# A change to a kernel

A Trainium2 kernel in Tile. Each change is traced through the code before it is run; then its result is given, and at the end why.

## The reference

~~~python
import math
import jax, jax.numpy as jnp
from jax import lax
import numpy as np
D_MODEL = 2048
BATCH = 1
SEQ = 512
DEPTH = 1
N_META = 16
BLOCK_Q = 128
SB_HEADS = 8
SB_HEAD_DIM = 128
SB_WIDTH = SB_HEADS * SB_HEAD_DIM
DIFF_HEADS = 8
DIFF_QK_DIM = 64
DIFF_V_DIM = 2 * DIFF_QK_DIM
DIFF_QK_WIDTH = DIFF_HEADS * 2 * DIFF_QK_DIM
DIFF_WIDTH = DIFF_HEADS * DIFF_V_DIM
MIX_WIDTH = SB_WIDTH + DIFF_WIDTH
IN_SIZES = (SB_WIDTH, SB_WIDTH, SB_WIDTH, SB_WIDTH,
            DIFF_QK_WIDTH, DIFF_QK_WIDTH, DIFF_WIDTH, DIFF_WIDTH)
IN_WIDTH = 4 * SB_WIDTH + 2 * DIFF_QK_WIDTH + 2 * DIFF_WIDTH
ROPE_THETA = 500000.0
ROT_DIM = DIFF_QK_DIM // 4
RMS_EPS = 1e-6
SUBLN_EPS = 1e-5
kernel_name = "hybrid_stickbreak_diffattn_layer"
def rms_norm(x, w, eps=RMS_EPS):
    xf = x.astype(jnp.float32)
    y = xf * lax.rsqrt(jnp.mean(xf * xf, axis=-1, keepdims=True) + eps)
    return (y * w.astype(jnp.float32)).astype(x.dtype)
def lambda_init_for(layer):
    return 0.8 - 0.6 * math.exp(-0.3 * layer)
def partial_rope(x, cos, sin):
    half = ROT_DIM // 2
    c = cos[None, :, None, None, :]
    s = sin[None, :, None, None, :]
    x1 = x[..., :half]
    x2 = x[..., half:ROT_DIM]
    return jnp.concatenate([x1 * c - x2 * s, x2 * c + x1 * s, x[..., ROT_DIM:]], axis=-1)
def stick_breaking_block(q, k, v, q_pos, k_pos):
    z = jnp.einsum('bhqd,bhkd->bhqk', q, k) / math.sqrt(q.shape[-1])
    mask = k_pos[None, :] < q_pos[:, None]
    log_beta = jax.nn.log_sigmoid(z)
    log_keep = jnp.where(mask, jax.nn.log_sigmoid(-z), 0.0)
    tail = lax.cumsum(log_keep, axis=3, reverse=True) - log_keep
    a = jnp.where(mask, jnp.exp(log_beta + tail), 0.0)
    return jnp.einsum('bhqk,bhkd->bhqd', a, v)
def diff_attention_block(q, k, v, lam, q_pos, k_pos):
    s = jnp.einsum('bhcqd,bhckd->bhcqk', q, k) / math.sqrt(q.shape[-1])
    mask = k_pos[None, :] <= q_pos[:, None]
    p = jax.nn.softmax(jnp.where(mask, s, -jnp.inf), axis=-1)
    w = p[:, :, 0] - lam * p[:, :, 1]
    return jnp.einsum('bhqk,bhkd->bhqd', w, v)
def setup_inputs(seed: int = 0) -> dict:
    key = jax.random.key(seed)
    ks = jax.random.split(key, 13)
    f32 = jnp.float32
    x = jax.random.normal(ks[0], (BATCH, SEQ, D_MODEL), f32)
    meta = jax.random.normal(ks[1], (N_META, D_MODEL), f32)
    norm_w = 1.0 + 0.02 * jax.random.normal(ks[2], (DEPTH, D_MODEL), f32)
    w_in = jax.random.normal(ks[3], (DEPTH, D_MODEL, IN_WIDTH), f32) * D_MODEL ** -0.5
    q_norm_w = 1.0 + 0.02 * jax.random.normal(ks[4], (DEPTH, DIFF_QK_DIM), f32)
    k_norm_w = 1.0 + 0.02 * jax.random.normal(ks[5], (DEPTH, DIFF_QK_DIM), f32)
    lambda_q1 = 0.1 * jax.random.normal(ks[6], (DEPTH, DIFF_QK_DIM), f32)
    lambda_k1 = 0.1 * jax.random.normal(ks[7], (DEPTH, DIFF_QK_DIM), f32)
    lambda_q2 = 0.1 * jax.random.normal(ks[8], (DEPTH, DIFF_QK_DIM), f32)
    lambda_k2 = 0.1 * jax.random.normal(ks[9], (DEPTH, DIFF_QK_DIM), f32)
    subln_w = 1.0 + 0.02 * jax.random.normal(ks[10], (DEPTH, DIFF_V_DIM), f32)
    w_out = jax.random.normal(ks[11], (DEPTH, MIX_WIDTH, D_MODEL), f32) * MIX_WIDTH ** -0.5
    return {"x": x, "meta": meta, "norm_w": norm_w, "w_in": w_in,
            "q_norm_w": q_norm_w, "k_norm_w": k_norm_w,
            "lambda_q1": lambda_q1, "lambda_k1": lambda_k1,
            "lambda_q2": lambda_q2, "lambda_k2": lambda_k2,
            "subln_w": subln_w, "w_out": w_out}
def reference(x, meta, norm_w, w_in, q_norm_w, k_norm_w, lambda_q1, lambda_k1,
              lambda_q2, lambda_k2, subln_w, w_out):
    f32 = jnp.float32
    b, seq = x.shape[0], x.shape[1]
    h = jnp.concatenate(
        [jnp.broadcast_to(meta[None].astype(x.dtype), (b, N_META, D_MODEL)), x], axis=1)
    t_all = h.shape[1]
    pos = jnp.arange(t_all, dtype=f32)
    inv_freq = ROPE_THETA ** (-jnp.arange(0, ROT_DIM, 2, dtype=f32) / ROT_DIM)
    ang = pos[:, None] * inv_freq[None, :]
    cos, sin = jnp.cos(ang), jnp.sin(ang)
    split_at = list(np.cumsum(IN_SIZES)[:-1])
    real_blocks = [(N_META + i * BLOCK_Q, N_META + (i + 1) * BLOCK_Q)
                   for i in range(seq // BLOCK_Q)]
    for l in range(DEPTH):
        last = l == DEPTH - 1
        q_start = N_META if last else 0
        blocks = ([] if last else [(0, N_META)]) + real_blocks
        lam_init = lambda_init_for(l)
        u = rms_norm(h, norm_w[l])
        proj = jnp.einsum('btd,de->bte', u, w_in[l])
        sb_q, sb_k, sb_v, sb_g, df_q, df_k, df_v, df_g = jnp.split(proj, split_at, axis=-1)
        def heads(t, n, d):
            return t.reshape(b, t.shape[1], n, d).transpose(0, 2, 1, 3).astype(f32)
        sbq = heads(sb_q[:, q_start:], SB_HEADS, SB_HEAD_DIM)
        sbk = heads(sb_k, SB_HEADS, SB_HEAD_DIM)
        sbv = heads(sb_v, SB_HEADS, SB_HEAD_DIM)
        dq = df_q.reshape(b, t_all, DIFF_HEADS, 2, DIFF_QK_DIM).astype(f32)
        dk = df_k.reshape(b, t_all, DIFF_HEADS, 2, DIFF_QK_DIM).astype(f32)
        dq = partial_rope(rms_norm(dq, q_norm_w[l]), cos, sin).transpose(0, 2, 3, 1, 4)
        dk = partial_rope(rms_norm(dk, k_norm_w[l]), cos, sin).transpose(0, 2, 3, 1, 4)
        dq = dq[:, :, :, q_start:]
        dv = heads(df_v, DIFF_HEADS, DIFF_V_DIM)
        lam = (jnp.exp(jnp.sum(lambda_q1[l].astype(f32) * lambda_k1[l].astype(f32)))
               - jnp.exp(jnp.sum(lambda_q2[l].astype(f32) * lambda_k2[l].astype(f32)))
               + lam_init)
        sb_outs, df_outs = [], []
        for (a, e) in blocks:
            q_pos = jnp.arange(a, e)
            k_pos = jnp.arange(e)
            qa, qe = a - q_start, e - q_start
            sb_outs.append(stick_breaking_block(
                sbq[:, :, qa:qe], sbk[:, :, :e], sbv[:, :, :e], q_pos, k_pos))
            df_outs.append(diff_attention_block(
                dq[:, :, :, qa:qe], dk[:, :, :, :e], dv[:, :, :e], lam, q_pos, k_pos))
        t_q = t_all - q_start
        sb_o = jnp.concatenate(sb_outs, axis=2).transpose(0, 2, 1, 3).reshape(b, t_q, SB_WIDTH)
        df_o = jnp.concatenate(df_outs, axis=2).transpose(0, 2, 1, 3)
        df_o = (rms_norm(df_o, subln_w[l], SUBLN_EPS) * (1.0 - lam_init)).reshape(b, t_q, DIFF_WIDTH)
        mixed = jnp.concatenate(
            [sb_o * jax.nn.silu(sb_g[:, q_start:].astype(f32)),
             df_o * jax.nn.silu(df_g[:, q_start:].astype(f32))], axis=-1).astype(h.dtype)
        y = jnp.einsum('bte,ed->btd', mixed, w_out[l])
        h = jnp.concatenate([h[:, :q_start], h[:, q_start:] + y], axis=1)
    return h[:, N_META:]
_drawn_inputs = setup_inputs
def setup_inputs(seed=0):
    import zlib
    import numpy as np
    out = dict(_drawn_inputs(seed))
    spreads = {}
    factors = {'norm_w': 3.761,
     'q_norm_w': 8.0,
     'k_norm_w': 8.0,
     'lambda_q1': 6.971,
     'lambda_k2': 8.0,
     'subln_w': 22.897}
    for name, (base, spread) in spreads.items():
        noise = np.random.default_rng([zlib.crc32(name.encode()), seed]).standard_normal(out[name].shape)
        drawn = base * np.exp(spread * noise) if base else spread * noise
        out[name] = __import__('jax').numpy.asarray(drawn.astype(out[name].dtype))
    for name, factor in factors.items():
        out[name] = (out[name] * factor).astype(out[name].dtype)
    return out
~~~

## The kernel

This version passes the check below. Parts that the changes do not touch are left out, as marked.

~~~python
import math
from contextlib import ExitStack
import numpy as np
import concourse.bacc as bacc
import concourse.bass as bass
import concourse.tile as tile
from concourse import mybir
from concourse.bass_utils import run_bass_kernel_spmd
F32 = mybir.dt.float32
F32R = mybir.dt.float32r
BF16 = mybir.dt.bfloat16
AF = mybir.ActivationFunctionType
ALU = mybir.AluOpType
AX = mybir.AxisListType
P = 128
META = 16
SEQ = 512
T = META + SEQ
QH = SEQ // 2
MH = META // 2
TH = QH + MH
KT = 16
NH = 8
NB = SEQ // P
NKB = 5
H = 7
F = 2 * H
PACE = 0.27
NP = KT - F
UNITS = (slice(0, 4), slice(4, H))
EPS = 1e-6
SUB_EPS = 1e-5
NEG = -1.0e30
SB_SCALE = 1.0 / math.sqrt(128.0)
DF_SCALE = 1.0 / 8.0
LAM_INIT = 0.8 - 0.6 * math.exp(-0.3 * 0)
C_ID, C_MSB, C_MDF, C_BLK, C_ONE = 0, 128, 256, 384, 512
C_COS = 640
C_SIN = C_COS + T
C_COL = C_SIN + T
C_N = C_COL + 8
M_NW, M_QW, M_KW, M_SW, M_LAM = 0, 16, 17, 18, 19
# ... lines 43 to 50 stand in the diff
        o += [("d_kv", h, 40 + h, 48 + h), ("d_qg", h, 32 + h, 56 + h)]
        o += [("s_kv", h, 8 + h, 16 + h), ("s_qg", h, h, 24 + h)]
    return o
def out_pairs():
    return [("o", 2 * i, 2 * i, 2 * i + 1) for i in range(8)]
def mix_order():
    return [e for h in range(NH) for e in (8 + h, h)]
def build(nc, tc, ctx, hT, win, wpl, xT, prm, cst, out):
    V, S, G, PE = nc.vector, nc.scalar, nc.gpsimd, nc.tensor
    hp = tc.high_priority
    cp = ctx.enter_context(tc.tile_pool(name="cp", bufs=1))
    up = ctx.enter_context(tc.tile_pool(name="up", bufs=1))
    wp = ctx.enter_context(tc.tile_pool(name="wp", bufs=1))
    ap_ = ctx.enter_context(tc.tile_pool(name="ap", bufs=1))
    ww = ctx.enter_context(tc.tile_pool(name="ww", bufs=1))
    sp = ctx.enter_context(tc.tile_pool(name="sp", bufs=1))
    pp = ctx.enter_context(tc.tile_pool(name="pp", bufs=2, space=bass.MemoryType.PSUM))
    dp = ctx.enter_context(tc.tile_pool(name="dp", bufs=1, space=bass.MemoryType.DRAM))
    def ps_at(name):
        return pp.tile([P, 1024], F32, tag="at", name=name)
    def ps_pj(name):
        return pp.tile([P, 512], F32, tag="pj", name=name, bufs=4)
    def st_tile(name):
        return ww.tile([P, T], F32, tag="st", name=name, bufs=5)
    def w1_tile(name, dt=F32):
        return ww.tile([P, T], dt, tag="w1", name=name, bufs=2)
    def w3_tile(name, dt=F32):
        return ww.tile([P, T], dt, tag="w3", name=name, bufs=1)
    def sh_tile(name):
        return ww.tile([P, T], F32, tag="sh", name=name)
    half = lambda t: t.rearrange("p (c n) -> p c n", c=2)
    def place(t, c, q):
        return [(t[:, META + c * QH:META + (c + 1) * QH], slice(0, QH))] + (
            [] if q else [(t[:, c * MH:(c + 1) * MH], slice(QH, TH))])
    half_ps = lambda t: t.rearrange("p (c n) -> p c n", c=2)[:, :, :TH]
    def split(hi, lo, src):
        S.activation(hi, src, AF.Copy)
        V.tensor_tensor(lo, src, hi.bitcast(F32), op=ALU.subtract)
    nc.scalar.preload_act_table_set("natural_log_exp_and_others")
    pr = cp.tile([P, M_LAM], F32, name="pr")
    nc.scalar.dma_start(pr, prm[:, :M_LAM])
    plan = pairs() + out_pairs()
# ... lines 93 to 99 stand in the diff
            nc.sync.dma_start(t, wpl[s])
        else:
            t = wp.tile([P, H, P], F32, tag="wr", name=f"wr{s}{which}", bufs=4)
            nc.sync.dma_start(t, win[s, QUADS.index(which)])
        raw[s, which] = t
    def w_loads(s):
        for which in (*QUADS, "pl") if s < len(plan) else ():
            w_load(s, which)
    def w_split(src, nm):
        n = src.shape[1]
        hi = wp.tile([P, 4, P], F32R, tag="wh", name=nm + "_h", bufs=5)[:, :n]
# ... lines 111 to 118 stand in the diff
            E = {"s1": G, "s2": G, "s4": V, "s3": V}[which] if s == 0 else G
            with hp(offset=600):
                E.tensor_tensor(raw[s, o][:, u], raw[s, x][:, u], raw[s, y][:, u], op=op)
    def w_prep(s, which, u=None, summed=False):
        for v in UNITS if u is None else (UNITS[u],):
            if which == "pl":
                v = slice(0, 2 * NP)
            elif not summed:
                w_sum(s, which, v)
            src = raw[s, SUMS[which][0] if which in SUMS else which]
            with hp(offset=600):
                wops.setdefault((s, which), []).append((v, *w_split(src[:, v], f"w{s}{which}{v.start}")))
            if which == "pl":
# ... lines 132 to 140 stand in the diff
    us = {k: tuple(up.tile([P, T], F32R, name=f"u{x}{k}") for x in "hl") for k in range(F, KT)}
    ut = [tuple(up.tile([P, 7, TH], F32R, name=f"ut{x}{k}") for x in "hl") for k in range(H)]
    def operands(k, x, y, n, E):
        hl = [t[:, :, :n] for t in ut[k]]
        xs, ys = half(x), half(y)
        split(*(t[:, B11] for t in hl), xs[:, 0])
        split(*(t[:, B21:B22 + 1] for t in hl), ys)
        for o, p, q in ((xs[:, 0], xs[:, 1], xs[:, 0]), (xs[:, 1], ys[:, 1], xs[:, 1]),
                        (ys[:, 1], ys[:, 1], xs[:, 0]), (ys[:, 0], ys[:, 0], ys[:, 1])):
            E.tensor_tensor(o, p, q, op=ALU.subtract)
        split(*(t[:, T1:T3 + 1] for t in hl), xs)
        split(*(t[:, T4:T2 + 1] for t in hl), ys)
    nw = lambda k: pr[:, M_NW + k:M_NW + k + 1]
    ones_in = ap_.tile([P, P], F32, tag="ath0", name="ones_in")
    V.memset(ones_in, 1.0 / 2048.0)
    cos_t = cp.tile([P, T], F32, name="cos_t")
    sin_t = cp.tile([P, T], F32, name="sin_t")
    rstd = cp.tile([P, T], F32, name="rstd")
    ps = ps_at("ps_ms")
    msv = half_ps(ps)
    hts = []
    for pool, tag, n in ((ww, "st", 5), (ww, "w1", 2), (ww, "w3", 1), (ww, "sh", 1), (sp, "vh", 1), (sp, "vl", 1)):
        hts += [pool.tile([P, T], F32, tag=tag, name=f"h_{tag}{j}", bufs=n) for j in range(n)]
    for pool, tag in ((sp, "sdk"), (ap_, "a")):
        t = pool.tile([P, 3, T], F32, tag=tag, name="h_" + tag)
        hts += [t[:, j] for j in range(3)]
    order_h = [k + j for k in range(H) for j in (0, H)] + list(range(F, KT))
    ht = dict(zip(order_h, hts))
    def h_load(k):
        nc.sync.dma_start(ht[k], hT[k])
    for j, k in enumerate(order_h):
        h_load(k)
        if j in (3, 5, 6, 7, 15):
            w_load(0, (*QUADS, "pl")[(3, 5, 6, 7, 15).index(j)])
    for j, k in enumerate(order_h):
        t = (cos_t, sin_t, rstd)[j % 3]
        if j in ():
            G.tensor_tensor(t, ht[k], ht[k], op=ALU.mult)
        else:
            S.activation(t, ht[k], AF.Square)
        for c in range(2):
            PE.matmul(msv[:, c], ones_in, t[:, c * TH:(c + 1) * TH], start=(j == 0), stop=(j == KT - 1))
        if k >= F:
            hi, lo = us[k]
            S.activation(hi, ht[k], AF.Copy, scale=nw(k))
            V.scalar_tensor_tensor(lo, ht[k], nw(k), hi.bitcast(F32), op0=ALU.mult, op1=ALU.subtract)
            continue
        V.tensor_scalar(ht[k], ht[k], nw(k), None, op0=ALU.mult)
# ... lines 189 to 198 stand in the diff
    nc.sync.dma_start(cols, cst[:, C_COL:C_COL + 8])
    nc.sync.dma_start(cos_t, cst[:, C_COS:C_COS + T])
    nc.sync.dma_start(sin_t, cst[:, C_SIN:C_SIN + T])
    blk64, e0, one128 = cols[:, 0:2], cols[:, 2:3], cols[:, 4:6]
    stage = st_tile("stage")[:, :512]
    nc.sync.dma_start(stage, cst[:, P:640])
    idb = cp.tile([P, P], BF16, name="idb")
    V.tensor_copy(idb, ident)
    msb = cp.tile([P, P], BF16, name="msb")
    V.tensor_copy(msb, stage[:, C_MSB - P:C_MSB])
    mdf = cp.tile([P, P], BF16, name="mdf")
    V.tensor_copy(mdf, stage[:, C_MDF - P:C_MDF])
    ones = cp.tile([P, 8], F32, name="ones")
    one = [ones[:, j:j + 1] for j in range(4)].pop
    ones_t = one()
    V.memset(ones_t, 1.0)
    mhalf = cp.tile([P, 2 * NKB], F32, name="mhalf")
    V.memset(mhalf, -0.5)
    t = w1_tile("rin_t")
    ms = w3_tile("rin_ms")
    for c in range(2):
        for dst, sl in place(ms, c, False):
            V.tensor_scalar(dst, msv[:, c, sl], EPS, None, op0=ALU.add)
    S.activation(t, ms, AF.Ln)
    S.activation(rstd, t, AF.Exp, scale=-0.5)
    G.tensor_tensor(t, rstd, rstd, op=ALU.mult)
    V.tensor_tensor(t, ms, t, op=ALU.mult)
    V.tensor_scalar(t, t, -0.5, 1.5, op0=ALU.mult, op1=ALU.add)
# ... lines 227 to 234 left out
    ps = ps_at("ps_rq")
# ... lines 236 to 245 left out
    V.tensor_tensor(rq2, rq, rq, op=ALU.mult)
    V.tensor_tensor(rk2, rk, rk, op=ALU.mult)
    nlam = one()
    lt = st_tile("lt")
    nc.sync.dma_start(lt[:, 128:384], prm[:, M_LAM:])
    lv = lt[:, 128:384].rearrange("p (a b d) -> p a b d", a=2, b=2)
    lt = lt[:, :128].rearrange("p (a d) -> p a d", a=2)
    ld = ones[:, 4:6]
    le = ones[:, 6:8]
    V.tensor_tensor(lt, lv[:, :, 0, :], lv[:, :, 1, :], op=ALU.mult)
    V.tensor_reduce(ld, lt, axis=AX.X, op=ALU.add)
    S.activation(le, ld, AF.Exp)
    V.tensor_tensor(nlam, le[:, 1:2], le[:, 0:1], op=ALU.subtract)
    V.tensor_scalar(nlam, nlam, -LAM_INIT, None, op0=ALU.add)
    qw8 = one()
    V.tensor_scalar(qw8, pr[:, M_QW:M_QW + 1], DF_SCALE, None, op0=ALU.mult)
    kw = pr[:, M_KW:M_KW + 1]
    sw8 = one()
    V.tensor_scalar(sw8, pr[:, M_SW:M_SW + 1], 1.0 - LAM_INIT, None, op0=ALU.mult)
    ops = {"s": us, "t": ut}
    def mm(o, w, u, start, stop, more=False):
        PE.matmul(o, w[0], u[0], start=start, stop=False, skip_group_check=more)
        PE.matmul(o, w[0], u[1], start=False, stop=False, skip_group_check=more)
        PE.matmul(o, w[1], u[0], start=False, stop=stop, skip_group_check=more)
    def product(o, ws, b, start=True, stop=True, more=False, u=None):
        m = o.shape[1]
        for v, *w in ws if u is None else (ws[u],):
# ... lines 273 to 348 stand in the diff
    G.memset(a_all, 0.0)
    a_t = [a_all[:, at_off[i]:at_off[i] + P * (i + 2)] for i in range(NB)]
    def v_tiles(raw_v, nm):
        G.tensor_tensor(raw_v, raw_v, rstd, op=ALU.mult)
        pt = ps_at(nm + "_pt")
        for b in range(NKB):
            m = min(P, T - b * P)
            PE.transpose(pt[:m, b * P:(b + 1) * P], raw_v[:, b * P:b * P + m], ident)
        vh = sp.tile([P, NKB, P], F32R, tag="vh", name=nm + "_vh")
        vl = sp.tile([P, NKB, P], F32R, tag="vl", name=nm + "_vl")
        pv = pt[:, :NKB * P].rearrange("p (b n) -> p b n", b=NKB)
        split(vh[:, :4], vl[:, :4], pv[:, :4])
        split(vh[:META, 4], vl[:META, 4], pv[:META, 4])
        return vh, vl
    def gate(g, nm, w_tile):
        gf = g[:, META:]
        G.tensor_tensor(gf, gf, rstd[:, META:], op=ALU.mult)
        sg = w_tile(nm + "_sg")[:, :SEQ]
        S.activation(sg, gf, AF.Sigmoid)
        G.tensor_tensor(gf, gf, sg, op=ALU.mult)
        return gf
    def s_views(ps, i):
        n = META + P * (i + 1)
        if n <= 512:
            return n, ps[:, :n], [(ps[:, :max(n, 256)], slice(0, max(n, 256)))], ps[:, n - P:n]
        v = half_ps(ps)
# ... lines 375 to 381 stand in the diff
            at = [ps_at(f"{nm}_at{j}") for j in range(2)]
        def turned(b):
            i0 = max(b - 1, 0)
            if last:
                pt = (at[0][:, :SEQ], at[1][:, :SEQ], at[1][:, SEQ:])[b % 3]
            else:
                pt = ps_at(f"{nm}_at{b}")[:, :SEQ]
            kk = P if b < 4 else META
            for i in range(i0, NB):
                PE.transpose(pt[:kk, i * P:(i + 1) * P], a_t[i][:, b * P:b * P + kk], ident)
            q0 = starts[b]
            h, l = (ap_.tile([P, SEQ - starts[b % 2]], F32R, tag=f"at{x}{b % 2}",
                             name=f"{nm}_a{x}{b}")[:kk, :SEQ - q0] for x in "hl")
            d = max(i0 * P, q0)
            split(h[:, d - q0:], l[:, d - q0:], pt[:kk, d:])
            if d > q0:
                for t in (h, l):
                    G.memset(t[:, :d - q0].bitcast(F32), 0.0)
            ops.append((b, kk, h, l))
        turned(0)
        yield 1.3
        turned(1)
        yield 1.3
        po = at[0][:, SEQ:] if last else ps_pj(nm + "_o")
        for n in range(NKB):
            b, kk, h, l = ops[n]
            qs = slice(starts[b], SEQ)
            for n_, (x, y) in enumerate(((vh, h), (vh, l), (vl, h))):
                PE.matmul(po[:, qs], x[:kk, b], y[:kk], start=(b == 0 and n_ == 0),
# ... lines 411 to 418 stand in the diff
    def mixed(e, gs):
        if e in order[-2:]:
            hi, lo = us[order.index(e)]
            split(half(hi)[:, :, :QH], half(lo)[:, :, :QH], half(gs))
        else:
            nc.sync.dma_start(mixed_d[e], gs)
    def sb_keys(hd, rk_, kst):
        nm = f"sb{hd}"
        yield 0.5
        G.tensor_tensor(rk_, rk_, rstd, op=ALU.mult)
        sk = sp.tile([P, 2, T], F32R, tag="sdk", name=nm + "_sk")
        split(sk[:, 0], sk[:, 1], rk_)
        kst.append(sk)
    def sb_head(hd, kst, rv, rq_, rg):
        nm = f"sb{hd}"
        sk = kst[0]
        kh, kl = sk[:, 0], sk[:, 1]
        qh, ql = (sp.tile([P, SEQ], F32R, tag=f"dq{j}", name=f"{nm}_q{j}") for j in range(2))
        split(qh, ql, rq_[:, META:])
        yield 2
        for i in range(NB):
            n, view, spans, diag = s_views(ps_at(f"{nm}_s{i}"), i)
            qs = slice(i * P, (i + 1) * P)
            for j, (o, cs) in enumerate(spans):
                PE.matmul(o, qh[:, qs], kh[:, cs], start=True, stop=False)
                if j == len(spans) - 1:
                    PE.matmul(diag, idb, msb, start=False, stop=False)
                PE.matmul(o, qh[:, qs], kl[:, cs], start=False, stop=False)
                PE.matmul(o, ql[:, qs], kh[:, cs], start=False, stop=True)
            keep = w1_tile(f"{nm}_k{i}")[:, :n]
            beta = w3_tile(f"{nm}_b{i}")[:, :n]
            S.activation(sview(keep, i), view, AF.Sigmoid, scale=nrqs[:, i:i + 1])
            S.activation(sview(beta, i), view, AF.Sigmoid, scale=rqs[:, i:i + 1])
            run = sh_tile(f"{nm}_r{i}")[:, :n]
            V.tensor_tensor_scan(run[:, ::-1], keep[:, ::-1], ones_t.to_broadcast([P, n]), 1.0,
                                 op0=ALU.mult, op1=ALU.mult)
            V.tensor_tensor(a_t[i][:, :n - 1], beta[:, :n - 1], run[:, 1:], op=ALU.mult)
            V.memset(a_t[i][:, n - 1:n], 0.0)
# ... lines 457 to 467 stand in the diff
        mixed(hd, gs)
        yield 1
    lo_half, hi_half = slice(0, 64), slice(64, 128)
    halves = (lo_half, hi_half)
    def rope(x, ts, nm):
        n = ts.stop - ts.start
        sh = sh_tile(nm + "_sh")[:, :n]
        V.stream_shuffle(sh, x, SHUF)
        G.tensor_tensor(sh, sh, sin_t[:, ts], op=ALU.mult)
        G.tensor_tensor(x, x, cos_t[:, ts], op=ALU.mult)
        V.tensor_tensor(x, x, sh, op=ALU.add)
    def small(nb, nm):
        return sp.tile([P, nb, 2], F32, tag="sm", name=nm, bufs=4)
    def rows_rsqrt(ms, nb, scale, scale2, eps, nm):
        bc = [P, nb, 2]
        m, r = small(nb, nm + "_m"), small(nb, nm + "_r")
        if scale2 is None:
            V.tensor_scalar(m, ms, eps, None, op0=ALU.add)
        else:
            V.tensor_tensor(m, ms, scale2.unsqueeze(2).to_broadcast(bc), op=ALU.mult)
            V.tensor_scalar(m, m, eps, None, op0=ALU.add)
        G.tensor_tensor(r, m, mhalf[:, :2 * nb].rearrange("p (a c) -> p a c", c=2), op=ALU.pow)
        if scale is not None:
            V.tensor_tensor(r, r, scale.unsqueeze(2).to_broadcast(bc), op=ALU.mult)
        return r
    def diff_q(hd, q, qst):
        nm = f"df{hd}"
        qf = q[:, META:]
        qsq = w1_tile(nm + "_qsq")[:, :SEQ]
        S.activation(qsq, qf, AF.Square)
        S.activation(qf, qf, AF.Copy, scale=qw8)
        yield 1.5
        pm = ps_at(nm + "_qm")
# ... lines 501 to 503 left out
        rope(qf, slice(META, T), nm + "_q")
        for c in range(2):
            t = sp.tile([P, SEQ], F32R, tag=f"dq{c}", name=f"{nm}_qs{c}")
            h = halves[c]
            S.activation(t[h], qf[h], AF.Copy)
            V.tensor_tensor(t[halves[1 - c]], qf[h], t[h].bitcast(F32), op=ALU.subtract)
            qst.append(t)
        qst.append(r)
        yield 4
    def diff_k(hd, k, kst):
        nm = f"df{hd}"
        ksq = w1_tile(nm + "_ksq")
        S.activation(ksq, k, AF.Square)
        S.activation(k, k, AF.Copy, scale=kw)
        yield 1.5
        pm = ps_at(nm + "_km")
# ... lines 520 to 523 left out
        G.memset(mk, 1.0)
# ... lines 525 to 531 left out
        bc = w3_tile(nm + "_bc")
        for c in range(2):
            nc.sync.dma_start(bc[halves[c]], rd[c:c + 1, :].to_broadcast([64, T]))
        rope(k, slice(0, T), nm + "_k")
# ... lines 536 to 538 left out
        for c in range(2):
            th, h = dk[:, c], halves[c]
            S.activation(th[h], k[h], AF.Copy)
            V.tensor_tensor(tl[h], k[h], th[h].bitcast(F32), op=ALU.subtract)
            V.tensor_copy(th[halves[1 - c]], th[h].bitcast(F32))
        kst.append(dk)
        yield 1
    def diff_head(hd, kst, rv, rq_, rg):
        nm = f"df{hd}"
        qst = []
        yield from diff_q(hd, rq_, qst)
        rqn = qst.pop()
        dk = kst[0]
        for i in range(NB):
            qs = slice(i * P, (i + 1) * P)
            pts = []
            sums = sp.tile([P, 2], F32, tag="sums", name=f"{nm}_sum{i}", bufs=2)
            for c in range(2):
                n, view, spans, diag = s_views(ps_at(f"{nm}_s{i}{c}"), i)
                for j, (o, cs) in enumerate(spans):
                    PE.matmul(o, qst[c][:, qs], dk[:, c, cs], start=True, stop=False)
                    if j == len(spans) - 1:
                        PE.matmul(diag, idb, mdf, start=False, stop=False)
                    PE.matmul(o, qst[c][halves[c], qs], dk[halves[c], 2, cs], start=False, stop=True)
                mxn = sp.tile([P, 1], F32, tag="mxn", name=f"{nm}_mx{i}{c}", bufs=4)
                V.tensor_reduce(mxn, view, axis=AX.XY if i == 3 else AX.X, op=ALU.max, negate=True)
                V.tensor_tensor(mxn, mxn, rqn[:, i, c:c + 1], op=ALU.mult)
                pt = (w1_tile, w3_tile)[c](f"{nm}_p{i}{c}")[:, :n]
                S.activation(sview(pt, i), view, AF.Exp, bias=mxn, scale=rqn[:, i, c:c + 1],
                             accum_out=sums[:, c:c + 1])
                pts.append(pt)
            rec = sp.tile([P, 2], F32, tag="rec", name=f"{nm}_rec{i}", bufs=2)
            V.reciprocal(rec, sums)
            cf = sp.tile([P, 1], F32, tag="cf", name=f"{nm}_cf{i}", bufs=2)
            V.tensor_tensor(cf, rec[:, 1:2], nlam, op=ALU.mult)
            V.tensor_scalar(pts[0], pts[0], rec[:, 0:1], None, op0=ALU.mult)
            V.scalar_tensor_tensor(a_t[i][:, :n], pts[1], cf, pts[0], op0=ALU.mult, op1=ALU.add)
# ... lines 576 to 585 stand in the diff
        yield 2
        pm = ps_at(nm + "_om")
        for i in range(NB):
            PE.matmul(pm[:, 2 * i:2 * i + 2], osq[:, i * P:(i + 1) * P], one128, start=True, stop=True)
        r = rows_rsqrt(pm[:, 0:8].rearrange("p (a c) -> p a c", c=2), NB, None, None, SUB_EPS, nm + "_o")
        rd = dp.tile([1, SEQ], F32, tag="ro", name=nm + "_ro", bufs=2)
        nc.sync.dma_start(rd.rearrange("o (b p) -> p (o b)", p=P), r[:, :, 0])
        bc = w3_tile(nm + "_bo")[:, :SEQ]
        nc.sync.dma_start(bc, rd.to_broadcast([P, SEQ]))
        V.scalar_tensor_tensor(gs, gs, sw8, bc, op0=ALU.mult, op1=ALU.mult)
        while hd == NH - 1 and not projected:
            yield 1
        mixed(8 + hd, gs)
        yield 1
    class Pace:
        def __init__(self):
            self.gen, self.left = None, 0.0
        def start(self, gen):
            self.drain()
            self.gen, self.left = gen, 0.0
        def tick(self, n=1.0):
            self.left -= n
            while self.gen is not None and self.left <= 0:
                x = next(self.gen, None)
                if x is None:
                    self.gen = None
                else:
                    self.left += x
        def drain(self):
            while self.gen is not None:
# ... lines 616 to 634 stand in the diff
        pace.start((diff_head if kind == "d_kv" else sb_head)(hd, kst, *res[1:]))
    for k in range(H):
        t = wp.tile([P, 2, SEQ], F32, tag="wr", name=f"mr{k}", bufs=4)
        for j in range(2):
            nc.sync.dma_start(t[:, j], mixed_d[order[k + j * H]])
        operands(k, t[:, 0], t[:, 1], QH, (V, G, V, G, V, G, V)[k])
    w_loads(last_in + 1)
    for _ in range(3):
# ... lines 643 to 649 stand in the diff
        xr = [st_tile(f"xr{s}_{e}")[:, :SEQ] for e in range(2)]
# ... lines 651 to 659 stand in the diff
def constants():
    c = np.zeros((P, C_N), np.float32)
    r = np.arange(P)
    c[:, C_ID:C_ID + P] = np.eye(P)
    c[:, C_MSB:C_MSB + P] = np.where(r[None, :] >= r[:, None], NEG, 0.0)
    c[:, C_MDF:C_MDF + P] = np.where(r[None, :] > r[:, None], NEG, 0.0)
    c[:, C_BLK:C_BLK + P] = np.where(r[None, :] // 64 == r[:, None] // 64, 1.0 / 64.0, 0.0)
    c[:, C_ONE:C_ONE + P] = 1.0 / 128.0
    inv = (np.float32(500000.0) ** (-np.arange(0, 16, 2, dtype=np.float32) / np.float32(16))).astype(np.float32)
    ang = np.arange(T, dtype=np.float32)[None, :] * inv[:, None]
    cos, sin = np.cos(ang).astype(np.float32), np.sin(ang).astype(np.float32)
    c[:, C_COS:C_COS + T] = 1.0
    for b in (0, 64):
        c[b:b + 8, C_COS:C_COS + T] = cos
        c[b + 8:b + 16, C_COS:C_COS + T] = cos
        c[b:b + 8, C_SIN:C_SIN + T] = -sin
        c[b + 8:b + 16, C_SIN:C_SIN + T] = sin
    c[:64, C_COL] = 1.0 / 64.0
    c[64:, C_COL + 1] = 1.0 / 64.0
    c[0, C_COL + 2] = 1.0
    c[:, C_COL + 4:C_COL + 6] = 1.0 / 128.0
    return c
def kernel(x, meta, norm_w, w_in, q_norm_w, k_norm_w, lambda_q1, lambda_k1,
           lambda_q2, lambda_k2, subln_w, w_out):
    f = lambda a: np.asarray(a)
    x, meta, w_in, w_out = f(x), f(meta), f(w_in), f(w_out)
    rows = [x[0, :QH], meta[:MH], x[0, QH:], meta[MH:]]
    hT = np.ascontiguousarray(np.concatenate(rows, 0).T.reshape(KT, P, T))
    w4 = w_in[0].reshape(KT, P, 64, P)
    o4 = w_out[0].reshape(KT, P, 16, P)[mix_order()]
    plan = [(w4, e) for _, _, *e in pairs()] + [(o4, e) for _, _, *e in out_pairs()]
    wi = np.empty((len(plan), 4, P, H, P), np.float32)
    wp = np.empty((len(plan), P, 2, NP, P), np.float32)
    for s, (w, es) in enumerate(plan):
        for q, (e, c) in enumerate(((1, 1), (0, 0), (1, 0), (0, 1))):
            wi[s, q] = w[c * H:(c + 1) * H, :, es[e], :].transpose(1, 0, 2)
        for e in range(2):
            wp[s, :, e] = w[F:, :, es[e], :].transpose(1, 0, 2)
    wp = wp.reshape(len(plan), P, 2 * NP, P)
    xT = np.ascontiguousarray(x[0].T.reshape(16, P, SEQ))
    lam = np.concatenate([f(a).reshape(64) for a in (lambda_q1, lambda_k1, lambda_q2, lambda_k2)])
    prm = np.concatenate([
        f(norm_w)[0].reshape(KT, P).T,
        np.tile(f(q_norm_w)[0], 2)[:, None],
        np.tile(f(k_norm_w)[0], 2)[:, None],
        f(subln_w)[0][:, None],
        np.broadcast_to(lam[None, :], (P, 256))], axis=1)
    prm = np.ascontiguousarray(prm)
    arrays = {"in_hT": hT, "in_win": wi, "in_wpl": wp, "in_xT": xT,
              "in_prm": prm, "in_cst": constants()}
    nc = bacc.Bacc("TRN2", target_bir_lowering=False, num_devices=1)
    args = [nc.dram_tensor(n, a.shape, mybir.dt.from_np(a.dtype), kind="ExternalInput").ap()
            for n, a in arrays.items()]
    out = nc.dram_tensor("out_0_dram", (2048, SEQ), F32, kind="ExternalOutput").ap()
    with tile.TileContext(nc, schedule_with_timeline_sim=True) as tc, ExitStack() as ctx:
        build(nc, tc, ctx, *args, out)
    r = run_bass_kernel_spmd(nc, [arrays], core_ids=[0])
    return np.ascontiguousarray(r.results[0]["out_0_dram"].T).reshape(1, SEQ, 2048)
~~~

## The check

Each version is built for the chip and then run in the instruction-level simulator with its race detector on. The run must end, and the outputs must be finite and agree with the reference within bounds. A version can fail by a data race, a semaphore race, a deadlock, NaN or inf, wrong values, a read of memory that it has not written, or a refusal by the build. The simulator fills memory that was never written with NaN and refuses most reads of bytes that still belong to an earlier tile. Tile gives a tile its slot at its first write; tiles of one tag take their slots in the order in which the code first writes them, while other ready work may be reordered; a deadlock over slots is found when the kernel is built.

## Change 1, to the kernel above

~~~diff
--- before.py
+++ after.py
@@ -43,8 +43,8 @@
 M_N = 19 + 256
 SHUF = [(j + 8) if j < 8 else (j - 8) if j < 16 else j for j in range(32)]
 B11, B21, B22, T1, T3, T4, T2 = range(7)
-STEPS = (("c", "a22", T4), ("a", "a11", B11), ("d", "s1", T1), ("b", "a12", B21),
-         ("a", "s2", T2), ("e", "s4", B22), ("a", "s3", T3))
+STEPS = (("a", "a11", B11), ("d", "s1", T1), ("a", "s2", T2), ("g", "s3", T3),
+         ("b", "a12", B21), ("c", "a22", T4), ("e", "s4", B22))
 def pairs():
     o = []
     for h in range(NH):
@@ -93,7 +93,7 @@
     last_in = len(pairs()) - 1
     raw = {}
     wops = {}
-    QUADS = ("a22", "a11", "a21", "a12")
+    QUADS = ("a11", "a21", "a22", "a12")
     def w_load(s, which):
         if which == "pl":
             t = wp.tile([P, 2 * NP, P], F32, tag="wp", name=f"wp{s}")
@@ -111,8 +111,8 @@
         lo = wp.tile([P, 4, P], F32R, tag="wl", name=nm + "_l", bufs=5)[:, :n]
         split(hi, lo, src)
         return hi, lo
-    SUMS = {"s1": ("a22", "a21", "a22", ALU.add), "s2": ("a22", "a22", "a11", ALU.subtract),
-            "s4": ("a12", "a12", "a22", ALU.subtract), "s3": ("a21", "a11", "a21", ALU.subtract)}
+    SUMS = {"s1": ("a21", "a21", "a22", ALU.add), "s2": ("a11", "a21", "a11", ALU.subtract),
+            "s3": ("a21", "a22", "a11", ALU.subtract), "s4": ("a12", "a12", "a11", ALU.subtract)}
     def w_sum(s, which, u):
         if which in SUMS:
             o, x, y, op = SUMS[which]
@@ -132,9 +132,9 @@
                 break
     def preps():
         for s in range(1, len(plan)):
-            while (s, "a22") not in raw:
+            while (s, "a11") not in raw:
                 yield
-            for which in [x for _, x, _ in STEPS] + ["pl"]:
+            for which in ("a11", "s1", "s2", "s3", "a12", "pl", "a22", "s4"):
                 w_prep(s, which)
                 yield
     ahead = preps()
@@ -189,10 +189,11 @@
         if k >= H:
             operands(k - H, ht[k - H], ht[k], TH, (V, G, V, G, V, G, V)[k - H])
         if k - H == 1:
-            for which in ("a22", "a11", "s1", "a12"):
-                w_prep(0, which, 0)
-            w_sum(0, "s2", UNITS[0])
-            w_prep(0, "s4", 0)
+            for which in ("a11", "s1", "s2", "s3", "a12", "a22", "s4"):
+                if which == "s2":
+                    w_sum(0, "s2", UNITS[0])
+                else:
+                    w_prep(0, which, 0)
     ident = cp.tile([P, P], F32, name="ident")
     nc.sync.dma_start(ident, cst[:, C_ID:C_ID + P])
     cols = cp.tile([P, 8], F32, name="cols")
@@ -273,76 +274,82 @@
             for k in range(v.start, v.stop):
                 mm(o, [x[:, k - v.start] for x in w], [x[:, b, :m] for x in ut[k]],
                    start and k == 0, stop and k == H - 1, more)
-            yield v.stop - v.start
+                yield
     def plain(o, e, c, ws, more):
         m = o.shape[1]
         for k in range(NP):
             mm(o, [x[:, e * NP + k] for x in ws[0][1:]], [x[:, c * TH:c * TH + m] for x in us[F + k]],
                False, more or k == NP - 1, more)
-        yield NP
+            yield
     def proj_pair(s, dst, base=None, wait=None):
         n = TH if plan[s][0][2:] == "kv" else QH
         banks = {}
         def bank(x):
             if x not in banks:
-                banks[x] = (ps_at if s == 0 and x == "e" else ps_pj)(f"pj{s}{x}")[:, :n]
+                if s == 0 and x in "ec":
+                    t = ps_at("pj0")
+                    banks["e"], banks["c"] = t[:, :n], t[:, 512:512 + n]
+                else:
+                    banks[x] = ps_pj(f"pj{s}{x}")[:, :n]
             return banks[x]
-        def copied(x, *add):
+        def copied(x):
             t = wp.tile([P, TH], F32, tag="ev", name=f"ev{s}_{x}", bufs=4)[:, :n]
             with hp(offset=600):
-                S.activation(t, bank(x[0]), AF.Copy)
-                for y in add:
-                    G.tensor_tensor(t, t, y, op=ALU.add)
+                S.activation(t, bank(x), AF.Copy)
             return t
+        def add(x, y):
+            with hp(offset=600):
+                G.tensor_tensor(x, x, y, op=ALU.add)
         def final(x, e, c, y):
+            yield from plain(bank(x), e, c, wops[s, "pl"], x == "g")
+            if base:
+                y = base(e, c)
             with hp(offset=600):
                 for d, sl in dst(e, c):
                     V.tensor_tensor(d, bank(x)[:, sl], y[:, sl], op=ALU.add)
-        def based(e, c):
-            return () if base is None else (base(e, c),)
-        read = {}
         if s == 0:
             for x, which, b in STEPS:
-                if which not in ("s2", "s3"):
+                if which != "s2":
                     yield from product(bank(x), wops[s, which], b, True, False, False, 0)
-        else:
-            w_loads(s + 1) if s != last_in else None
-        for j, (x, which, b) in enumerate(STEPS):
-            last = x in "ad"
+        elif s != last_in:
+            w_loads(s + 1)
+        for x, which, b in STEPS:
+            more = which == "s2"
             if s == 0:
-                if which in ("s2", "s3"):
-                    w_prep(s, which, summed=which == "s2")
-                else:
-                    w_prep(s, which, 1)
+                if more:
+                    w_prep(s, which, 0, True)
+                w_prep(s, which, 1)
                 if which == "a12":
-                    w_sum(s, "s2", UNITS[1])
-                if j == len(STEPS) - 1:
                     w_prep(s, "pl")
-                    w_loads(1)
-                    next(ahead)
-                    next(ahead)
-                    next(ahead)
-            more = which in ("s2", "s3")
             whole = s > 0 or more
-            yield from product(bank(x), wops[s, which], b, whole and not more, last, more, None if whole else 1)
-            if s > 0:
-                next(ahead, None)
+            yield from product(bank(x), wops[s, which], b, whole and not more, x in "agd", more, None if whole else 1)
+            next(ahead, None)
             if which == "a11":
-                read["m1"] = copied("a1", *based(0, 0))
+                m1 = copied(x)
+                if base:
+                    add(base(0, 0), m1)
             elif which == "s1":
-                read["m5"] = copied("d")
+                m5 = copied(x)
+            elif which == "s3":
+                m7 = copied(x)
+                add(m7, u2)
+                if base:
+                    add(base(1, 0), m7)
             elif which == "s2":
-                read["u2"] = copied("a2", read["m5"], *based(0, 1))
+                u2 = copied(x)
+                add(m5, u2)
                 if base:
-                    with hp(offset=600):
-                        G.tensor_tensor(read["m5"], read["m5"], base(1, 1), op=ALU.add)
-            elif which == "s3":
-                read["u3"] = copied("a3", *based(1, 0))
+                    add(base(0, 1), m5)
+                    add(base(1, 1), m5)
+            elif wait is None:
+                yield from final(x, *{"b": (0, 0, m1), "e": (0, 1, m5), "c": (1, 0, m7)}[x])
+            if s == 0 and which == "s3":
+                w_loads(1)
         if wait:
             yield from wait()
-        for x, e, c, y in (("b", 0, 0, "m1"), ("e", 0, 1, "u2"), ("c", 1, 0, "u3"), ("a", 1, 1, "m5")):
-            yield from plain(bank(x), e, c, wops[s, "pl"], x == "a")
-            final(x, e, c, read[y])
+            for x, e, c, y in (("b", 0, 0, m1), ("e", 0, 1, m5), ("c", 1, 0, m7)):
+                yield from final(x, e, c, y)
+        yield from final("g", 1, 1, m5)
         next(ahead, None)
     at_off = [0, 256, 640, 1152]
     a_all = ap_.tile([P, 1792], F32, tag="a", name="a_all")
@@ -375,7 +382,7 @@
         return n, v, [(v[:, c], slice(c * TH, (c + 1) * TH)) for c in range(2)], v[:, 1, TH - P:]
     def sview(t, i):
         return t if i < 3 else half(t)
-    def pv_product(vh, vl, nm, res, last=False):
+    def pv_product(vh, vl, nm, res, gate, last=False):
         starts = [0, 112, 240, 256, 256]
         ops = []
         if last:
@@ -411,8 +418,10 @@
                           stop=(b == NKB - 1 and n_ == 2))
             if n + 2 < NKB:
                 turned(n + 2)
+            if n == 1:
+                gs = gate()
             yield 1.3
-        res.append(po)
+        res += [po, gs]
     mixed_d = [dp.tile([P, SEQ], F32, tag=f"mix{e}", name=f"mixd{e}") for e in range(16)]
     order = mix_order()
     projected = []
@@ -457,11 +466,10 @@
             yield 1.5 if i < 3 else 2.5
         vh, vl = v_tiles(rv, nm)
         yield 1
-        gs = gate(rg, nm, w1_tile)
         res = []
         last = hd == NH - 1
-        yield from pv_product(vh, vl, nm, res, last)
-        po = res[0]
+        yield from pv_product(vh, vl, nm, res, lambda: gate(rg, nm, w1_tile), last)
+        po, gs = res
         V.tensor_tensor(gs, po, gs, op=ALU.mult)
         while hd == NH - 1 and not projected:
             yield 1
@@ -576,10 +584,9 @@
             yield (2.2, 3.3, 2.5, 2.5)[i]
         vh, vl = v_tiles(rv, nm)
         yield 1
-        gs = gate(rg, nm, w3_tile)
         res = []
-        yield from pv_product(vh, vl, nm, res)
-        po = res[0]
+        yield from pv_product(vh, vl, nm, res, lambda: gate(rg, nm, w3_tile))
+        po, gs = res
         osq = w1_tile(nm + "_osq")[:, :SEQ]
         S.activation(osq, po, AF.Square)
         V.tensor_tensor(gs, po, gs, op=ALU.mult)
@@ -616,19 +623,19 @@
                 self.left = 0
                 self.tick()
     pace, early = Pace(), Pace()
-    def step(n, *paces):
+    def step(*paces):
         for p in paces:
-            p.tick(n * PACE)
+            p.tick(PACE)
     for s in range(0, last_in + 1, 2):
         kind, hd = plan[s][0], plan[s][1]
         kst = []
         res = [st_tile(f"o{s}{x}") for x in "ab"]
-        for n in proj_pair(s, lambda e, c: place(res[e], c, False)):
-            step(n, pace)
+        for _ in proj_pair(s, lambda e, c: place(res[e], c, False)):
+            step(pace)
         early.start((diff_k if kind == "d_kv" else sb_keys)(hd, res[0], kst))
         res += [st_tile(f"o{s + 1}{x}") for x in "ab"]
-        for n in proj_pair(s + 1, lambda e, c: place(res[2 + e], c, True)):
-            step(n, early, pace)
+        for _ in proj_pair(s + 1, lambda e, c: place(res[2 + e], c, True)):
+            step(early, pace)
         early.drain()
         if s + 1 == last_in:
             projected.append(s)
@@ -643,7 +650,7 @@
         next(ahead)
     def last_head():
         while pace.gen is not None:
-            yield 1
+            yield
     for s in range(last_in + 1, len(plan)):
         last = s == len(plan) - 1
         rows = plan[s][2:]
@@ -651,9 +658,9 @@
         for t, r in zip(xr, rows):
             nc.sync.dma_start(t, xT[r])
         part = lambda e, c: half(xr[e])[:, c]
-        for n in proj_pair(s, lambda e, c: [(part(e, c), slice(0, QH))], part,
+        for _ in proj_pair(s, lambda e, c: [(part(e, c), slice(0, QH))], part,
                            last_head if s == last_in + 1 else None):
-            step(n, pace)
+            step(pace)
         for t, r in zip(xr, rows):
             for c in range(2) if last else (slice(0, 2),):
                 nc.sync.dma_start(half(out[r * P:(r + 1) * P])[:, c], half(t)[:, c])
~~~

### Trace

1. Hunks in order.
   - `STEPS`: new product order, and bank "g" for `s3`.
   - `QUADS`: new order of names. It indexes `win` in DRAM and sets load order for tag "wr" (4 slots).
   - `SUMS`: new in-place sums over the raw quadrants.
   - `preps`: waits on "a11"; new order of splits into tags "wh"/"wl" (5 slots each).
   - Preparation of pair 0: six unit-0 splits, formerly five.
   - `product`, `plain`, `proj_pair`: bare yields, one "at" tile holding banks e and c of pair 0, tag "ev" (4 slots), `final` now containing `plain`.
   - `pv_product` and the two heads: the gate becomes a callback run at `n == 1`.
   - `step` and the driver loops: constant pace. `last_head`: bare yield.

2. Right-hand operands, from unchanged `operands`. Successive subtractions give T1 = b12-b11, T3 = b22-b12, T2 = b22-T1, T4 = b21-T2. B11, B21 and B22 are the raw blocks.

3. New `SUMS`, with A the named weight blocks. s1 goes into "a21" as A21+A22. s2 goes into "a11" as s1-A11. s3 goes into "a21" as `a22 - a11` = A22-(A21+A22-A11) = A11-A21. s4 goes into "a12" as A12-s2. These are the Winograd sums. The old s1 overwrote "a22"; now "a22" stays raw, so its split after s3 reads the true block. "a11" is split before s2 overwrites it in every prep order. For pair 0, unit 0 of s2 is summed early and split later with `summed=True`, from "a11", which still holds it.

4. The outputs. Bank a is m1, copied, then s2·T2 accumulates into it with start False, giving u2 = m1+m6. `add(m5, u2)` makes m5+u2. `add(m7, u2)` makes u3. b: A12·B21+m1. e: s4·B22+(m5+u2). c: A22·T4+u3, where T4 already carries the minus sign. g: m7, then `plain` with `more` true, plus (m5+u2). All four blocks are right in terms of the names A11..A22. With `base`, the sums are folded into `xr` and `final` reads `base(e, c)` as y, so the residual enters once per block.

5. Do the names still fetch the right DRAM blocks? `w_load` runs `nc.sync.dma_start(t, win[s, QUADS.index(which)])`. The host fills `wi[s, q]` with `for q, (e, c) in enumerate(((1, 1), (0, 0), (1, 0), (0, 1)))`, where e is the output row block and c the contraction half. The diff has no hunk in `kernel`. Before, QUADS was ("a22","a11","a21","a12"), so q=0 was a22=(1,1), q=1 a11=(0,0), q=2 a21=(1,0), q=3 a12=(0,1): a match.

6. After, "a11" has index 0 and receives block (1,1). "a21" has index 1 and receives (0,0). "a22" has index 2 and receives (1,0). "a12" has index 3 and still receives (0,1). Three of four labels are wrong. The load positions for pair 0, `(*QUADS, "pl")[...]`, pick only the time of a load; the index still goes through `QUADS.index`.

7. Could the relabelling cancel? Block c11 is computed as A11·b11+A12·b21, now W(1,1)·b11+W(0,1)·b21, where W(0,0)·b11+W(0,1)·b21 is needed. Block c21 is A21·b11+A22·b21, now W(0,0)·b11+W(1,0)·b21, where W(1,0)·b11+W(1,1)·b21 is needed. `place(res[e], c, ...)` and `plain` keep the old meaning of e and c, so nothing undoes this. The error covers contraction tiles 0..13 of 16 in all 32 input pairs and 8 output pairs. The weights are independent normal draws, so the projections are finite and unrelated to the reference's.

8. Is there a build refusal or deadlock first? "wh" has 5 slots. In pair 0 the sixth unit-0 split (s4) waits for the first (a11), whose readers are unit-0 matmuls that depend on `ut[0..3]` and bank a, not on s4. That closes.

9. Later in pair 0, `next(ahead)` yields idly through s3, then traces (1,a11) after the a12 product, (1,s1) after a22 and (1,s2) after s4. Before the split of (0,s4) unit 1, "wh" can hold pl(0), two of (1,a11) and two of (1,s1): five. pl(0) itself waits on s4 through `final("e", ...)`. A way out exists: the product (1,a11) needs its splits, `ut` and the next "pj" slot, which bank d of pair 0 gave up after the m5 copy. It does not depend on s4, and ready work may be reordered ahead, so it can free two slots.

10. "wr" in the same stretch: (1,s1) needs a21(1) and a22(1). The s3 split frees a21(0), which a11(1) takes; the a22 split frees another. The third comes from a11(0), whose last reader is the sum of s4 unit 1. That sum needs no "wh" slot and is on VectorE for pair 0. No cycle appears in the printed lines.

11. PSUM: "pj" has 4 slots for a, d, g, b in pair 0. The "at" tile holds e at columns 0..263 and c at 512..775, each in its own 2 KiB bank, so neither opening matmul disturbs the other's group. The Trainium skill says the first matmul of a group clears written-bits over its own bank and the quadrants it writes. For s > 0, in a pair without a head's `_o` tile in "pj", c and e take slots given up by a and d after their copies. Bank g stays closed to new openings until its `plain`, which starts with start False and accumulates onto m7.

12. "ev": m1, m5, u2, m7 are four live tiles in 4 slots, and each has a later reader that frees it. The in-place GPSIMD adds touch only SBUF, which suits the Trainium skill's rule that this engine cannot reach PSUM.

13. The gate callback: `gs` is set at n == 1 of five trips, before `res += [po, gs]`, and both heads unpack two values. `rg` is complete when the head starts, since `res[1:]` is passed after both pairs. `last_head` now yields None, and its consumer ignores the value.

14. Weighing: a slot deadlock around (0,s4) is possible only if the builder refuses to move the (1,a11) product ahead, and the facts given allow that move. The mislabelled weight blocks are certain on every schedule, shapes and DMA sizes are unchanged, and values stay finite. The forecast is that the run ends and the comparison with the reference fails.

Verdict before the run: it gives wrong values (chance of passing: 3 in 100).

### Result

The version gave wrong values.

~~~text
output 0 (1, 512, 2048): relative error 1.414e+00 (under 2e-2 is asked for); farthest at (0, 301, 1902): -117.9873046875 for 153.1798553466797
~~~

## Trying a fix

Steps 5 to 7 found this fault: `QUADS` was reordered without its host table. The finite 1.414e+00 against 2e-2, and -117.9873046875 for 153.1798553466797 at (0, 301, 1902), fit unrelated projections. The host order must match; this keeps the new load order.

~~~diff
--- before.py
+++ after.py
@@ -699,5 +699,5 @@
     wp = np.empty((len(plan), P, 2, NP, P), np.float32)
     for s, (w, es) in enumerate(plan):
-        for q, (e, c) in enumerate(((1, 1), (0, 0), (1, 0), (0, 1))):
+        for q, (e, c) in enumerate(((0, 0), (1, 0), (1, 1), (0, 1))):
             wi[s, q] = w[c * H:(c + 1) * H, :, es[e], :].transpose(1, 0, 2)
         for e in range(2):
~~~

Indices 0 to 3 now hold (0, 0), (1, 0), (1, 1) and (0, 1), as a11, a21, a22 and a12 require, for both input and output pairs. Array shapes, device instructions and slots stay unchanged, and the failed run already ended with finite values. The sums and residual additions check out algebraically. A second numerical slip in a left-out line could still be hidden, but that is unlikely. Chance of passing: 96 in 100.

The patched version passed the check.

The run confirms that the host order was the only fault this check meets; the patched version was not run on a chip. The patch cures it and gives up nothing: sums, slots and load order stay. Reordering `QUADS` back would also match, but would lose the new load order. The try's "unrelated projections" is too strong: "a12" and the two `plain` tiles stayed right, so each projection kept a correct part.

## Why change 1 failed

The deciding rule comes from the code: `w_load` takes its block by `QUADS.index(which)`, so the (e, c) order in which the host fills `wi[s, q]` must be the order of `QUADS`. Before the change the old list ("a22", "a11", "a21", "a12") matched that host line entry by entry. A chip would compute from the same mislabelled blocks, so it would be harmed as well (not run).

The trace in hindsight. The forecast was right, and by the real cause. Steps 5 and 6 decided it by setting `QUADS.index(which)` against the unchanged host order. Recounted: the T and s sums, six unit-0 splits against five, 32 and 8 pairs, columns 0..263 and 512..775, four "ev" tiles. Step 7 is right that nothing cancels but goes too far in two clauses: contraction tiles 0..13 are wrong in output row block 1, but only 0..6 in row block 0, where "a12" is still right; with that half and the two `plain` tiles kept, the projections are wrong but not unrelated to the reference's. Steps 8 to 10 left the slot deadlock partly to how freely the builder reorders; the failing version already ended with values, so the build found no deadlock, and the patched version keeps the same prep order and slots. No step rested on left-out lines.

To carry over. When a change reorders a name list whose index selects a block of a host-packed DRAM array, check the host's packing order entry by entry against the new list, even where the algebra over the names is right.
